# A change to a kernel

A Trainium2 kernel in Tile. Each change is traced through the code before it is run; then its result is given, and at the end why.

## The inputs

From the reference program:

~~~python
D_MODEL = 1024
BATCH = 1
SEQ = 2048
DEPTH = 1
CTX_LEN = 256
GRID_W = 64
W_CONV = D_MODEL
W_LRU = D_MODEL
LRU_BLOCKS = 8
LRU_BW = W_LRU // LRU_BLOCKS
CONV_A_WIDTH = 3
CONV_B_WIDTH = 4
LRU_C = 8.0
RMS_EPS = 1e-6
PROJ_WIDTHS = (W_CONV, W_CONV, W_CONV, W_CONV, W_LRU, W_LRU, D_MODEL, D_MODEL)
SPLIT_POINTS = tuple(int(v) for v in np.cumsum(PROJ_WIDTHS)[:-1])
D_IN = int(sum(PROJ_WIDTHS))
kernel_name = "hybrid_shortconv_rglru_dit_block"
_drawn_inputs = setup_inputs
def setup_inputs(seed: int = 0) -> dict:
    key = jax.random.key(seed)
    ks = jax.random.split(key, 20)
    f32 = jnp.float32
    nrm = lambda k, shape, s: jax.random.normal(k, shape, f32) * s
    x = nrm(ks[0], (BATCH, SEQ, D_MODEL), 1.0)
    c = nrm(ks[1], (BATCH, D_MODEL), 1.0)
    ctx = nrm(ks[2], (BATCH, CTX_LEN, D_MODEL), 1.0)
    c_ctx = nrm(ks[3], (D_MODEL,), 1.0)
    w_ada = nrm(ks[4], (DEPTH, D_MODEL, 3 * D_MODEL), D_MODEL ** -0.5)
    b_ada = nrm(ks[5], (DEPTH, 3 * D_MODEL), 0.02)
    norm_g = 1.0 + nrm(ks[6], (DEPTH, D_MODEL), 0.05)
    w_in = nrm(ks[7], (DEPTH, D_MODEL, D_IN), D_MODEL ** -0.5)
    conv3_w = nrm(ks[8], (DEPTH, CONV_A_WIDTH, W_CONV), CONV_A_WIDTH ** -0.5)
    conv4_w = nrm(ks[9], (DEPTH, CONV_B_WIDTH, W_LRU), CONV_B_WIDTH ** -0.5)
    conv4_b = nrm(ks[10], (DEPTH, W_LRU), 0.02)
    lru_wr = nrm(ks[11], (DEPTH, 2, LRU_BLOCKS, LRU_BW, LRU_BW), LRU_BW ** -0.5)
    lru_br = nrm(ks[12], (DEPTH, 2, W_LRU), 0.02)
    lru_wi = nrm(ks[13], (DEPTH, 2, LRU_BLOCKS, LRU_BW, LRU_BW), LRU_BW ** -0.5)
    lru_bi = nrm(ks[14], (DEPTH, 2, W_LRU), 0.02)
    a_pow = jax.random.uniform(ks[15], (DEPTH, 2, W_LRU), f32, 0.9, 0.999)
    base = a_pow ** (1.0 / LRU_C)
    lru_lambda = jnp.log(base) - jnp.log1p(-base)
    w_out_a = nrm(ks[16], (DEPTH, W_CONV, D_MODEL), W_CONV ** -0.5)
    w_out_b = nrm(ks[17], (DEPTH, W_LRU, D_MODEL), W_LRU ** -0.5)
    w_o = nrm(ks[18], (DEPTH, D_MODEL, D_MODEL), D_MODEL ** -0.5)
    final_g = 1.0 + nrm(ks[19], (D_MODEL,), 0.05)
    return {"x": x, "c": c, "ctx": ctx, "c_ctx": c_ctx, "w_ada": w_ada, "b_ada": b_ada,
            "norm_g": norm_g, "w_in": w_in, "conv3_w": conv3_w, "conv4_w": conv4_w,
            "conv4_b": conv4_b, "lru_wr": lru_wr, "lru_br": lru_br, "lru_wi": lru_wi,
            "lru_bi": lru_bi, "lru_lambda": lru_lambda, "w_out_a": w_out_a,
            "w_out_b": w_out_b, "w_o": w_o, "final_g": final_g}
def setup_inputs(seed=0):
    import zlib
    import numpy as np
    out = dict(_drawn_inputs(seed))
    spreads = {}
    factors = {'ctx': 10.762, 'lru_br': 26.868, 'lru_bi': 8.0}
    for name, (base, spread) in spreads.items():
        noise = np.random.default_rng([zlib.crc32(name.encode()), seed]).standard_normal(out[name].shape)
        drawn = base * np.exp(spread * noise) if base else spread * noise
        out[name] = __import__('jax').numpy.asarray(drawn.astype(out[name].dtype))
    for name, factor in factors.items():
        out[name] = (out[name] * factor).astype(out[name].dtype)
    return out
~~~

## The kernel

This version passes the check below.

~~~python
from contextlib import ExitStack
import concourse.bass as bass
import concourse.tile as tile
from concourse import mybir
from concourse._compat import with_exitstack
F32 = mybir.dt.float32
F32R = mybir.dt.float32r
AF = mybir.ActivationFunctionType
ALU = mybir.AluOpType
PSUM = bass.MemoryType.PSUM
P = 128
D = 1024
K = D // P
SEQ = 2048
CTX = 256
T = 512
NT = SEQ // T
ROW = 64
EPS = 1e-6
PARAMS = (("g", K), ("bada", 3 * K), ("w3", 3 * K), ("w4", 4 * K), ("b4", K), ("br", 2 * K),
          ("bi", 2 * K), ("lam", 2 * K), ("fg", K), ("c", K), ("cc", K))
NPAR = sum(n for _, n in PARAMS)
@with_exitstack
def trunk(ctx: ExitStack, tc: tile.TileContext, par, eye2, xT, ctxT, wada, wgate, crow, win, woa, wob, wo, lru, out):
    nc = tc.nc
    act, dve, pe = nc.scalar, nc.vector, nc.tensor
    A = act.activation
    def load(dst, src):
        nc.sync.dma_start(out=dst, in_=src)
    def stt(o, a, s, b, op0, op1, **kw):
        dve.scalar_tensor_tensor(o, a, s, b, op0=op0, op1=op1, **kw)
    M, AD, SU = ALU.mult, ALU.add, ALU.subtract
    ps = ctx.enter_context(tc.tile_pool(name="ps", bufs=6, space=PSUM))
    bd = ctx.enter_context(tc.tile_pool(name="bd", bufs=2, space=PSUM))
    cst = ctx.enter_context(tc.tile_pool(name="cst", bufs=1))
    big = ctx.enter_context(tc.tile_pool(name="big", bufs=4))
    wp = ctx.enter_context(tc.tile_pool(name="wp", bufs=2))
    def acc(name):
        return ps.tile([P, T], F32, tag="acc", name=name)
    h_dram = tc.dram_tile([2, P, K, T], F32, name="h_dram")
    pk_dram = tc.dram_tile([K, 2, P, 3, T], F32, name="pk_dram")
    yl_dram = tc.dram_tile([K, NT, P, T], F32, name="yl_dram")
    pa_dram = tc.dram_tile([K, NT, P, T], F32, name="pa_dram")
    ctx.enter_context(tc.manual_schedule())
    pr = cst.tile([P, NPAR], F32, name="pr")
    load(pr, par)
    eye = cst.tile([2, 2], F32, name="eye")
    load(eye, eye2)
    pv, o = {}, 0
    for nme, n in PARAMS:
        pv[nme] = pr[:, o:o + n]
        o += n
    def col(nme, j):
        return pv[nme][:, j:j + 1]
    ones = cst.tile([P, P], F32, name="ones")
    dve.memset(ones, 1.0)
    epsd = cst.tile([P, 1], F32, name="epsd")
    dve.memset(epsd, EPS)
    sc = cst.tile([P, K, 2], F32, name="sc")
    A(sc[:, :, 0], pv["c"], AF.Sigmoid)
    A(sc[:, :, 1], pv["cc"], AF.Sigmoid)
    dve.tensor_mul(sc[:, :, 0], sc[:, :, 0], pv["c"])
    dve.tensor_mul(sc[:, :, 1], sc[:, :, 1], pv["cc"])
    ns = cst.tile([P, 2 * K], F32, name="ns")
    hs = cst.tile([P, 2 * K], F32, name="hs")
    st = cst.tile([P, K, 2], F32, name="st")
    ab = cst.tile([P, 2, 2, K], F32, name="ab")
    gate = cst.tile([P, K], F32, name="gate")
    order = []
    for hf in range(2):
        for c in range(K):
            order += [win[4 * K + c], win[2 * K + c], win[c], win[K + c], win[3 * K + c]]
        order += [win[6 * K + d] for d in range(K)]
        order += [woa[d] for d in range(K)]
    for hf in range(2):
        order += [win[5 * K + c] for c in range(K)]
        order += [win[7 * K + d] for d in range(K)]
        order += [wob[d] for d in range(K)]
        order += [wo[d] for d in range(K)]
    raws, parts, special = {}, {}, {}
    def fetch(i):
        if i < len(order) and i not in raws:
            raws[i] = wp.tile([P, K, P], F32, tag="wr", name=f"wr{i}")
            load(raws[i], order[i])
    def split(i):
        if i >= len(order):
            return
        fetch(i)
        if i in special:
            hi, lo = special[i]()
        else:
            hi = wp.tile([P, K, P], F32R, tag="wh", name=f"wh{i}")
            lo = wp.tile([P, K, P], F32R, tag="wl", name=f"wl{i}")
        A(hi, raws[i], AF.Copy)
        dve.tensor_sub(lo, raws[i], hi)
        parts[i] = (hi, lo)
        fetch(i + 1)
    def gemm(dst, w, x, passes=(0, 1, 2), ks=range(K)):
        (wh, wl), (xh, xl) = w, x
        for j in passes:
            a, b = ((wh, xh), (wl, xh), (wh, xl))[j]
            for k in ks:
                pe.matmul(dst, a[:, k, :], b[:, k, :], start=j == 0 and k == 0, stop=j == 2 and k == K - 1)
    def unit(i, t, x, mid=None):
        a = acc(f"a{i}_{t}")
        if mid:
            gemm(a, parts[i], x[t], (0,))
            mid()
            gemm(a, parts[i], x[t], (1, 2))
        else:
            gemm(a, parts[i], x[t])
        return a
    def rsq(dst, ss, tmp):
        A(dst, ss, AF.Ln, bias=epsd, scale=1.0 / D)
        A(dst, dst, AF.Exp, scale=-0.5)
        stt(tmp, dst, -0.5 / D, dst, M, M)
        stt(tmp, ss, D * EPS, tmp, AD, M)
        stt(dst, tmp, 1.5, dst, AD, M)
    def bcast_sum(src):
        a = acc("ss")
        n = src.shape[-1]
        pe.matmul(a[:, :n], ones, src, start=True, stop=True)
        return a[:, :n]
    def pq(tag, name, dt=F32R):
        return big.tile([P, K, T], dt, tag=tag, name=name)
    def pair(tag, name):
        return [(pq(tag, f"{name}{t}h"), pq(tag, f"{name}{t}l")) for t in range(2)]
    lag = []
    def flush():
        while lag:
            lag.pop(0)()
    def put(dst, k, x):
        hi, lo = dst[0][:, k, :], dst[1][:, k, :]
        A(hi, x, AF.Copy)
        lag.append(lambda: dve.tensor_sub(lo, x, hi))
    def put_h(dst, k, x):
        hi, lo = dst[0][:, k, :], dst[1][:, k, :]
        b = ab[:, 0, 1, k:k + 1]
        A(hi, x, AF.Identity, bias=b)
        lag.append(lambda: stt(lo, x, b, hi, AD, SU))
    def mod(x, rs, k, v=0):
        stt(x, x, ab[:, v, 0, k:k + 1], rs, M, M)
    hT = pair("P", "hA")
    cxs = ExitStack()
    cx = cxs.enter_context(tc.tile_pool(name="cx", bufs=1))
    hc = cx.tile([P, K, CTX], F32, name="hc")
    xs = [pq("Q", f"xs{t}", F32) for t in range(2)]
    qt = pq("Q", "qt", F32)
    rss = [qt[:, 0, :], qt[:, 1, :], qt[:, 2, :CTX]]
    w23 = []
    def square(x, n, key, j):
        sq = qt[:, key:K:K - 1 - key, :n] if j == 0 else qt[:, 3 + 2 * (j % 2):5 + 2 * (j % 2), :n]
        A(sq, x[:, 2 * j:2 * j + 2, :], AF.Square)
        return sq
    def sums(x, n, key):
        s2 = square(x, n, key, 0)
        for j in range(1, K // 2):
            dve.tensor_add(s2, s2, square(x, n, key, j))
        dve.tensor_add(rss[key], rss[key], qt[:, K - 1, :n])
    def newton(key, n, b):
        tmp_, r = qt[:, K - 1, :n], rss[key]
        stt(tmp_, r, -0.5 / D, r, M, M)
        stt(tmp_, b, D * EPS, tmp_, AD, M)
        stt(r, tmp_, 1.5, r, AD, M)
    def hmod(t, *ks):
        for k in ks:
            mod(xs[t][:, k, :], rss[t], k)
    def hput(t, *ks):
        for k in ks:
            put_h(hT[t], k, xs[t][:, k, :])
    def los(n):
        for _ in range(n):
            lag.pop(0)()
    def rln(key, b):
        A(rss[key], b, AF.Ln, bias=epsd, scale=1.0 / D)
        A(rss[key], rss[key], AF.Exp, scale=-0.5)
    def hcmod(k):
        mod(hc[:, k, :], rss[2], k, 1)
        A(hc[:, k, :], hc[:, k, :], AF.Identity, bias=ab[:, 1, 1, k:k + 1])
    def wdest(j):
        def f():
            if not w23:
                w23.append(pq("Q", "w23"))
            return [w23[0][:, :, (2 * j + h) * P:(2 * j + h + 1) * P] for h in range(2)]
        return f
    def wdest4():
        w = pq("Q", "w4x")
        return w[:, :, 0:P], w[:, :, P:2 * P]
    special[2], special[3], special[4] = wdest(0), wdest(1), wdest4
    with tc.tile_pool(name="s0", bufs=1) as s0:
        wcs = {}
        def xload(t):
            for j in range(2):
                k = slice(j * K // 2, (j + 1) * K // 2)
                load(xs[t][:, k, :], xT[t, :, k, :])
        def wload(m, mid=None):
            wcs[m] = s0.tile([P, K, 4 * P], F32, tag="wc", name=f"wc{m}", bufs=2)
            for j in range(2):
                k = slice(j * K // 2, (j + 1) * K // 2)
                load(wcs[m][:, k, :], wada[m, :, k, :])
                if mid and j == 0:
                    xload(0)
        wload(0)
        wload(1, "x0")
        lam = pv["lam"]
        t0 = s0.tile([P, 2 * K], F32, name="t0")
        t1 = s0.tile([P, 2 * K], F32, name="t1")
        q = s0.tile([P, 2 * K], F32, name="q")
        stt(t0, lam, -1.0, lam, M, ALU.max)
        A(t0, t0, AF.Exp, scale=-1.0)
        dve.tensor_scalar(q, t0, 2.0, None, op0=AD)
        dve.reciprocal(q, q)
        dve.tensor_mul(q, q, t0)
        dve.tensor_mul(t0, q, q)
        dve.memset(t1, 1.0 / 19)
        for j in range(17, 0, -2):
            dve.tensor_mul(t1, t1, t0)
            dve.tensor_scalar(t1, t1, 1.0 / j, None, op0=AD)
        dve.tensor_mul(t1, t1, q)
        dve.tensor_scalar(q, lam, -1.0, 0.0, op0=M, op1=ALU.max)
        stt(t1, t1, 2.0, q, M, AD)
        dve.tensor_scalar(ns, t1, -8.0, None, op0=M)
        dve.tensor_scalar(hs, t1, 4.0, None, op0=M)
        rows = {}
        def matvec(m, ks=range(K)):
            if 0 in ks:
                rows[m] = acc(f"row{m}")[:2, :]
            for k in ks:
                pe.matmul(rows[m], sc[:, k, :], wcs[m][:, k, :], start=k == 0, stop=k == K - 1)
        def evac(m):
            r = rows[m]
            rows[m] = s0.tile([2, 4 * P], F32, tag="rows", name=f"rows{m}", bufs=2)
            A(rows[m], r, AF.Copy)
        def turn(m):
            mv = bd.tile([P, T], F32, tag="bd", name="mods")[:, :8].rearrange("p (a j v) -> p a j v", a=2, j=2)
            for a in range(2):
                for j in range(2):
                    q_ = (2 * a + j) * P
                    pe.matmul(mv[:, a, j, :], rows[m][:, q_:q_ + P], eye, start=True, stop=True)
            k = 2 * m
            for v in range(2):
                s_, b_ = ab[:, v, 0, k:k + 2], ab[:, v, 1, k:k + 2]
                dve.tensor_add(s_, mv[:, 0, :, v], pv["bada"][:, K + k:K + k + 2])
                dve.tensor_add(b_, mv[:, 1, :, v], pv["bada"][:, k:k + 2])
                stt(s_, s_, 1.0, pv["g"][:, k:k + 2], AD, M)
        matvec(0)
        wload(2)
        evac(0)
        sums(xs[0], T, 0)
        matvec(1, range(4))
        turn(0)
        matvec(1, range(4, 6))
        b0 = bcast_sum(rss[0])
        rln(0, b0)
        matvec(1, range(6, K))
        wload(3)
        fetch(0)
        fetch(1)
        load(hc, ctxT)
        xload(1)
        evac(1)
        newton(0, T, b0)
        matvec(2, range(5))
        turn(1)
        matvec(2, range(5, K))
        hmod(0, 0, 1)
        hput(0, 0, 1)
        hmod(0, 2, 3)
        evac(2)
        hput(0, 2, 3)
        los(4)
        matvec(3, range(4))
        turn(2)
        matvec(3, range(4, K))
        hmod(0, 4, 5)
        split(0)
        hput(0, 4, 5)
        los(2)
        split(1)
        evac(3)
        sums(hc, CTX, 2)
        aL, aG = acc("aL"), acc("aG")
        k6, k8 = range(6), range(6, K)
        def lg(p_, ks):
            for i, a in enumerate((aL, aG)):
                gemm(a, parts[i], hT[0], (p_,), ks)
        lg(0, k6)
        turn(3)
        hmod(0, 6, 7)
        hput(0, 6, 7)
        los(2)
    lg(1, k6)
    b2 = bcast_sum(rss[2])
    lg(0, k8)
    lg(1, k8)
    lg(2, range(K))
    for half in range(2):
        base = half * 7 * K
        ya = []
        with tc.tile_pool(name=f"lp{half}", bufs=1) as lp:
            def lt(tag, bufs=1, shape=(P, T), dt=F32):
                return lp.tile(list(shape), dt, tag=tag, name=tag, bufs=bufs)
            def scan(o, a, u, init):
                dve.tensor_tensor_scan(o, a, u, init, op0=M, op1=AD)
            wrs = {}
            def bd_fetch(c):
                if c < K:
                    wrs[c] = lt("br", 1, (P, 4, P))
                    load(wrs[c], lru[c])
            bd_fetch(0)
            def step(c):
                S = {}
                i0 = base + 5 * c
                def bd_split():
                    S["bw"] = lt("bh", 1, (P, 4, P), F32R), lt("bl", 1, (P, 4, P), F32R)
                    A(S["bw"][0], wrs[c], AF.Copy)
                    dve.tensor_sub(S["bw"][1], wrs[c], S["bw"][0])
                    bd_fetch(c + 1)
                def conv4(a, xc, r):
                    A(xc, a, AF.Identity, scale=col("w4", 2 * K + c), bias=col("b4", c))
                    av = a.rearrange("p (g r) -> p g r", r=r)
                    xv = xc.rearrange("p (g r) -> p g r", r=r)
                    stt(xv[:, :, 2:], av[:, :, :r - 2], col("w4", c), xv[:, :, 2:], M, AD)
                    stt(xv[:, :, 1:], av[:, :, :r - 1], col("w4", K + c), xv[:, :, 1:], M, AD)
                    stt(xv[:, :, :r - 1], av[:, :, 1:], col("w4", 3 * K + c), xv[:, :, :r - 1], M, AD)
                def split_x(xc):
                    n = xc.shape[-1]
                    xh, xl = lt("xh", 1, dt=F32R)[:, :n], lt("xl", 1, dt=F32R)[:, :n]
                    A(xh, xc, AF.Copy)
                    dve.tensor_sub(xl, xc, xh)
                    S["x"] = (xh, xl)
                def alloc_gates(t, n=T):
                    pk = lt("pk", 2, (P, 3, T))
                    S[t, 0] = [lt(x)[:, :n] for x in ("rf", "if", "af")]
                    S[t, 1] = [lt("rb")[:, :n], pk[:, 1, :n], pk[:, 0, :n]]
                    S[t] = pk
                def bdmm(t, d, n=T):
                    (bh, bl), (xh, xl) = S["bw"], S["x"]
                    S["g"] = g = []
                    p_ = bd.tile([P, T], F32, tag="bd", name="bdp") if n < T else None
                    for j in range(2):
                        if n < T:
                            q_ = p_[:, j * n:(j + 1) * n]
                        else:
                            q_ = bd.tile([P, T], F32, tag="bd", name="bdp")
                        for m, (w, v) in enumerate(((bh, xh), (bl, xh), (bh, xl))):
                            pe.matmul(q_, w[:, 2 * d + j, :], v, start=m == 0, stop=m == 2)
                        g.append(q_)
                def sig(t, d):
                    for q_, dst, b in zip(S["g"], S[t, d], ("br", "bi")):
                        A(dst, q_, AF.Sigmoid, bias=col(b, d * K + c))
                def decay(t):
                    for d in range(2):
                        r, i, a = S[t, d]
                        A(a, r, AF.Exp, scale=ns[:, d * K + c:d * K + c + 1])
                        A(r, r, AF.Tanh, scale=hs[:, d * K + c:d * K + c + 1])
                    for d in range(2):
                        A(S[t, d][0], S[t, d][0], AF.Sqrt)
                def drive(t, xc, d):
                    r, i, a = S[t, d]
                    dve.tensor_mul(i, i, xc)
                    stt(r, a, 1.0, r, AD, M)
                    dve.tensor_mul(i, i, r)
                def cx_gemm(w=None):
                    a = acc("ac")[:, :CTX]
                    for k in range(K):
                        pe.matmul(a, (raws[i0] if w is None else w)[:, k, :], hc[:, k, :], start=k == 0, stop=k == K - 1)
                    S["xcc"] = lt("xc", 2)[:, :CTX]
                    conv4(a, S["xcc"], CTX)
                    split_x(S["xcc"])
                def cx_bd():
                    alloc_gates("c", CTX)
                    for d in range(2):
                        bdmm("c", d, CTX)
                        sig("c", d)
                def cx_scan():
                    decay("c")
                    pk = S["c"]
                    drive("c", S["xcc"], 0)
                    r, i, a = S["c", 0]
                    scan(pk[:, 2, :CTX], a, i, 0.0)
                    dve.tensor_copy(st[:, c, 0:1], pk[:, 2, CTX - 1:CTX])
                    drive("c", S["xcc"], 1)
                    r, i, a = S["c", 1]
                    scan(i[:, ::-1], a[:, ::-1], i[:, ::-1], 0.0)
                    dve.tensor_copy(st[:, c, 1:2], i[:, 0:1])
                def conv_x(t, a):
                    S["xc", t] = lt("xc", 2)
                    conv4(a, S["xc", t], ROW)
                def gc(t, a):
                    S["gc", t] = lt("gc", 2)
                    A(S["gc", t], a, AF.Copy)
                def scans(t):
                    pk = S[t]
                    drive(t, S["xc", t], 0)
                    r, i, a = S[t, 0]
                    init = st[:, c, 0:1] if t == 0 else S[0][:, 2, T - 1:T]
                    scan(pk[:, 2, :], a, i, init)
                    drive(t, S["xc", t], 1)
                    if half == 0:
                        load(pk_dram[c, t], pk)
                    if t == 1:
                        dve.tensor_copy(st[:, c, 0:1], pk[:, 2, T - 1:T])
                        if half == 1:
                            for tt in (1, 0):
                                pk = S[tt]
                                init = st[:, c, 1:2] if tt else S[1][:, 1, 0:1]
                                scan(pk[:, 1, ::-1], pk[:, 0, ::-1], pk[:, 1, ::-1], init)
                                dve.tensor_add(pk[:, 2, :], pk[:, 2, :], pk[:, 1, :])
                                load(yl_dram[c, 2 + tt], pk[:, 2, :])
                            dve.tensor_copy(st[:, c, 1:2], S[0][:, 1, 0:1])
                def conv3(t, a):
                    cv = S["gc", t]
                    dve.tensor_mul(cv, a, cv)
                    y = S["y", t] = lt("cn", 2)
                    dve.tensor_scalar(y, cv, col("w3", K + c), None, op0=M)
                    cv_, yv = (z.rearrange("p (g r) -> p g r", r=ROW) for z in (cv, y))
                    stt(yv[:, :, 1:], cv_[:, :, :ROW - 1], col("w3", c), yv[:, :, 1:], M, AD)
                    stt(yv[:, :, :ROW - 1], cv_[:, :, 1:], col("w3", 2 * K + c), yv[:, :, :ROW - 1], M, AD)
                def gb(t, a):
                    dve.tensor_mul(S["y", t], S["y", t], a)
                def za(t, a):
                    sg = lt("sg", 2)
                    A(sg, a, AF.Sigmoid)
                    dve.tensor_mul(sg, sg, a)
                    dve.tensor_mul(S["y", t], S["y", t], sg)
                    flush()
                    if not ya:
                        ya.extend(pair("Q", f"ya{half}"))
                    put(ya[t], c, S["y", t])
                if half == 0 and c == 0:
                    split(2)
                    w0 = lt("pk", 2, (P, 3, T))[:, :2, :].rearrange("p a (b n) -> p (a b) n", n=P)
                    load(w0, order[0])
                    sums(xs[1], T, 1)
                    split(3)
                    load(h_dram[0], xs[0])
                    conv_x(0, aL)
                    bs = []
                    aV = unit(2, 0, hT, lambda: bs.append(bcast_sum(rss[1])))
                    b1 = bs[0]
                    A(rss[2], b2, AF.Ln, bias=epsd, scale=1.0 / D)
                    A(rss[1], b1, AF.Ln, bias=epsd, scale=1.0 / D)
                    A(rss[1], rss[1], AF.Exp, scale=-0.5)
                    A(rss[2], rss[2], AF.Exp, scale=-0.5)
                    newton(1, T, b1)
                    newton(2, CTX, b2)
                    gc(0, aG)
                    hmod(1, 0, 1)
                    hput(1, 0, 1)
                    for k in range(K):
                        hcmod(k)
                    split(4)
                    aB = unit(3, 0, hT)
                    cx_gemm(w0)
                    hmod(1, 2, 3, 4, 5, 6, 7)
                    hput(1, 2, 3, 4, 5, 6, 7)
                    bd_split()
                    aZ = unit(4, 0, hT)
                    cx_bd()
                    flush()
                    split_x(S["xc", 0])
                    load(h_dram[1], xs[1])
                    a = unit(0, 1, hT)
                    alloc_gates(0)
                    bdmm(0, 0)
                    cx_scan()
                    sig(0, 0)
                    conv3(0, aV)
                    gb(0, aB)
                    split(5)
                    conv_x(1, a)
                    a = unit(1, 1, hT)
                    bdmm(0, 1)
                    sig(0, 1)
                    split_x(S["xc", 1])
                    decay(0)
                    gc(1, a)
                    split(6)
                    za(0, aZ)
                    scans(0)
                    a = unit(2, 1, hT)
                    alloc_gates(1)
                    bdmm(1, 0)
                    sig(1, 0)
                    conv3(1, a)
                    a = unit(3, 1, hT)
                    bdmm(1, 1)
                    sig(1, 1)
                    decay(1)
                    gb(1, a)
                    a = unit(4, 1, hT)
                    scans(1)
                    za(1, a)
                    return
                if half == 0:
                    cx_gemm()
                a = unit(i0, 0, hT)
                bd_split()
                if half == 0:
                    cx_bd()
                conv_x(0, a)
                if half == 0:
                    cx_scan()
                split_x(S["xc", 0])
                flush()
                a = unit(i0, 1, hT)
                split(i0 + 2)
                conv_x(1, a)
                a = unit(i0 + 1, 0, hT)
                gc(0, a)
                alloc_gates(0)
                bdmm(0, 0)
                sig(0, 0)
                a = unit(i0 + 1, 1, hT)
                bdmm(0, 1)
                split(i0 + 3)
                gc(1, a)
                sig(0, 1)
                split_x(S["xc", 1])
                decay(0)
                a = unit(i0 + 2, 0, hT)
                conv3(0, a)
                scans(0)
                a = unit(i0 + 2, 1, hT)
                alloc_gates(1)
                bdmm(1, 0)
                split(i0 + 4)
                sig(1, 0)
                conv3(1, a)
                a = unit(i0 + 3, 0, hT)
                bdmm(1, 1)
                sig(1, 1)
                decay(1)
                gb(0, a)
                a = unit(i0 + 3, 1, hT)
                split(i0 + 5)
                gb(1, a)
                scans(1)
                a = unit(i0 + 4, 0, hT)
                za(0, a)
                a = unit(i0 + 4, 1, hT)
                split(i0 + 6)
                za(1, a)
            for c in range(K):
                step(c)
            flush()
        if half == 0:
            cxs.close()
        with tc.tile_pool(name=f"op{half}", bufs=1) as op:
            sgs, rst, xps = {}, {}, {}
            def xfetch(n):
                if half == 0 and n < 16:
                    xps[n] = op.tile([P, 2, T], F32, tag="xp", name=f"xp{n}", bufs=3)
                    load(xps[n], xT[2 + n % 8 // 4, :, 2 * (n % 4):2 * (n % 4) + 2, :])
            xfetch(0)
            xfetch(1)
            i0 = base + 5 * K
            for n in range(2 * K):
                d, t = n // 2, n % 2
                a = unit(i0 + d, t, hT)
                if t:
                    split(i0 + d + 2)
                s = sgs[d, t] = op.tile([P, T], F32, tag="sm", name="sm", bufs=16)
                A(s, a, AF.Sigmoid)
                if half == 0 and n < 8:
                    tt, x = 2 + n // 4, xps.pop(n)
                    if n % 4 == 0:
                        rst[tt] = op.tile([P, T], F32, tag=f"ss{tt}", name=f"ss{tt}")
                    for j in range(2):
                        if n % 4 == 0 and j == 0:
                            A(rst[tt], x[:, 0, :], AF.Square)
                        else:
                            A(x[:, j, :], x[:, j, :], AF.Square)
                            dve.tensor_add(rst[tt], rst[tt], x[:, j, :])
                    xfetch(n + 2)
                if half == 0 and n in (8, 10):
                    tt = 2 + (n - 8) // 2
                    rsq(rst[tt], bcast_sum(rst[tt]), op.tile([P, T], F32, tag="tm", name="tm2"))
            if half == 0:
                hN = pair("P", "hB")
            i0 = base + 6 * K
            for n in range(2 * K):
                d, t = n // 2, n % 2
                a = unit(i0 + d, t, ya)
                if t:
                    split(i0 + d + 2)
                s = sgs[d, t]
                dve.tensor_mul(s, s, a)
                load(pa_dram[d, 2 * half + t], s)
                if half == 0 and n < 8:
                    x, tt = xps.pop(8 + n), n // 4
                    for j in range(2):
                        k = 2 * (n % 4) + j
                        mod(x[:, j, :], rst[2 + tt], k)
                        put_h(hN[tt], k, x[:, j, :])
                    flush()
                    xfetch(n + 10)
        if half == 0:
            hT = hN
    bp = ctx.enter_context(tc.tile_pool(name="bp", bufs=1))
    tail = []
    def w4(name):
        return bp.tile([P, 2, T], F32, tag="w4", name=name, bufs=8)
    def tmp(name):
        return bp.tile([P, T], F32, tag="tp", name=name, bufs=7)
    LAST = ((1, 0, T), (0, 0, T // 2), (0, T // 2, T // 2))
    lds, ldq = [], []
    for half in (1, 0):
        h2 = slice(2 * half, 2 * half + 2)
        lds += [yl_dram[d, h2].rearrange("t p n -> p t n") for d in range(K)]
        lds += [pa_dram[d, h2].rearrange("t p n -> p t n") for d in range(K)]
        if half == 1:
            lds += [xT[h2, :, d, :].rearrange("t p n -> p t n") for d in range(K)]
        else:
            lds += [xT[t, :, 2 * j:2 * j + 2, n:n + m] for t, n, m in LAST for j in range(4)]
    def ld_fetch():
        if lds:
            src = lds.pop(0)
            x = bp.tile([P, 2, T], F32, tag="ld", name="ld", bufs=2)[:, :, :src.shape[-1]]
            load(x, src)
            ldq.append(x)
    def ld():
        x = ldq.pop(0)
        ld_fetch()
        return x
    def norm_out(zt, ss, n, dsts):
        rsq(ss, bcast_sum(ss), tmp("tm3")[:, :n])
        out_jobs = []
        for d in range(K):
            def job(d=d):
                z = zt(d)
                stt(z, z, col("fg", d), ss, M, M)
                if dsts(d):
                    load(*dsts(d))
            out_jobs.append(job)
        return out_jobs
    for half in (1, 0):
        base = 14 * K + (1 - half) * 4 * K
        yb = pair("Q" if half else "P", f"yb{half}")
        if half == 1:
            ld_fetch()
            cb = w4("cb")
            cv = cb.rearrange("p t n -> p (t n)")
            sb = w4("sb")
            sv = sb.rearrange("p t n -> p (t n)")
            load(cv, crow.broadcast_to([P, D]))
            A(sv, cv, AF.Sigmoid)
            dve.tensor_mul(cv, cv, sv)
        for c in range(K):
            if half == 1:
                wg = w4("wg").rearrange("p t n -> p (t n)")
                load(wg, wgate[c])
            yl = ld()
            for t in range(2):
                a = unit(base + c, t, hT)
                if t:
                    split(base + c + 2)
                flush()
                s = tmp("sz")
                A(s, a, AF.Sigmoid)
                dve.tensor_mul(s, s, a)
                dve.tensor_mul(s, s, yl[:, t, :])
                put(yb[t], c, s)
                if half == 1 and t == 0:
                    stt(wg, wg, 1.0, cv, M, M, accum_out=gate[:, c:c + 1])
                if tail:
                    tail.pop(0)()
        flush()
        while tail:
            tail.pop(0)()
        if half == 1:
            dve.tensor_add(gate, gate, pv["bada"][:, 2 * K:])
        sgs, pks = {}, {}
        def pk_fetch(n):
            if half == 1 and n < 2 * K:
                pks[n] = [tmp("pk") for _ in range(3)]
                for j in range(3):
                    load(pks[n][j], pk_dram[n // 2, 1 - n % 2, :, j, :])
        pk_fetch(0)
        i0 = base + K
        for n in range(2 * K):
            d, t = n // 2, n % 2
            if t == 0:
                sgs[d] = w4("smb")
            a = unit(i0 + d, t, hT)
            if t:
                split(i0 + d + 2)
            A(sgs[d][:, t, :], a, AF.Sigmoid)
            if half == 1:
                pk_fetch(n + 1)
                ab_, ub, hf = pks.pop(n)
                dve.tensor_tensor_scan(ub[:, ::-1], ab_[:, ::-1], ub[:, ::-1], st[:, d, 1:2], op0=M, op1=AD)
                dve.tensor_copy(st[:, d, 1:2], ub[:, 0:1])
                dve.tensor_add(hf, hf, ub)
                load(yl_dram[d, 1 - t], hf)
        mg = pair("P" if half else "Q", f"mg{half}")
        i0 = base + 2 * K
        for d in range(K):
            pa = ld()
            for t in range(2):
                a = unit(i0 + d, t, yb)
                if t:
                    split(i0 + d + 2)
                flush()
                s = tmp("mgt")
                dve.tensor_mul(s, sgs[d][:, t, :], a)
                dve.tensor_add(s, s, pa[:, t, :])
                put(mg[t], d, s)
        flush()
        i0 = base + 3 * K
        zs = {}
        if half == 1:
            hT = pair("Q", "hC")
            hxs = {}
            def hx_fetch(n):
                if n < 2 * K:
                    hxs[n] = tmp("hx")
                    load(hxs[n], h_dram[n // K, :, n % K, :])
            ssq = [tmp(f"ssq{t}") for t in range(2)]
            hx_fetch(0)
            hx_fetch(1)
            for d in range(K):
                xt = ld()
                z = zs[d] = w4("z")
                for t in range(2):
                    n = 2 * d + t
                    a = unit(i0 + d, t, mg)
                    if t:
                        split(i0 + d + 2)
                    stt(z[:, t, :], a, gate[:, d:d + 1], xt[:, t, :], M, AD)
                    flush()
                    hx = hxs.pop(n)
                    put_h(hT[n // K], n % K, hx)
                    hx_fetch(n + 2)
                    if d == 0:
                        A(ssq[t], z[:, t, :], AF.Square)
                    else:
                        s = tmp("sqt")
                        A(s, z[:, t, :], AF.Square)
                        dve.tensor_add(ssq[t], ssq[t], s)
            flush()
            def start(t, zs=zs, ssq=ssq):
                tail.extend(norm_out(
                    lambda d: zs[d][:, t, :], ssq[t], T,
                    lambda d: (out[d, :, (2 + t) * T:(3 + t) * T], zs[d][:, t, :])))
            tail.append(lambda: (start(0), start(1)))
        else:
            for j in range(K):
                def dest(j=j):
                    if "w" not in zs:
                        zs["w"] = [pq("P", f"wo{n}") for n in range(4)]
                    q_ = slice((j % 4) * P, (j % 4 + 1) * P)
                    return [zs["w"][2 * h + j // 4][:, :, q_] for h in range(2)]
                if j >= 2:
                    special[i0 + j] = dest
            for t, n0, n in LAST:
                ss = tmp("ss")[:, :n]
                sl = slice(n0, n0 + n)
                for d in range(K):
                    if d % 2 == 0:
                        xt = ld()
                        if n0 == 0:
                            zs[t, d // 2] = w4("z")
                    z = zs[t, d // 2][:, d % 2, sl]
                    a = acc("ao")[:, :n]
                    gemm(a, parts[i0 + d], [v[:, :, sl] for v in mg[t]])
                    if t:
                        split(i0 + d + 2)
                    stt(z, a, gate[:, d:d + 1], xt[:, d % 2, :], M, AD)
                    if d == 0:
                        A(ss, z, AF.Square)
                    else:
                        s = tmp("sqt")[:, :n]
                        A(s, z, AF.Square)
                        dve.tensor_add(ss, ss, s)
                    if tail:
                        tail.pop(0)()
                def begin(t=t, n0=n0, n=n, ss=ss, sl=sl):
                    tail.extend(norm_out(
                        lambda d: zs[t, d // 2][:, d % 2, sl], ss, n,
                        lambda d: d % 2 and (
                            out[d - 1:d + 1, :, t * T + n0:t * T + n0 + n].rearrange("d p n -> p d n"),
                            zs[t, d // 2][:, :, sl])))
                tail.append(begin)
            while tail:
                tail.pop(0)()
def kernel(**inputs):
    import numpy as _np
    import concourse.bacc as _bacc
    import concourse.tile as _tile
    from concourse import mybir as _mybir
    from concourse.bass_utils import run_bass_kernel_spmd as _run
    g = {k: _np.asarray(v) for k, v in inputs.items()}
    def cols(v):
        return v.reshape(-1, P).T
    def blocks(w):
        return w.reshape(K, P, -1, P).transpose(2, 1, 0, 3)
    par = _np.concatenate([cols(v) for v in (
        g["norm_g"], g["b_ada"], g["conv3_w"], g["conv4_w"], g["conv4_b"], g["lru_br"], g["lru_bi"],
        g["lru_lambda"], g["final_g"], g["c"], g["c_ctx"])], axis=1)
    wa = g["w_ada"][0]
    ss = wa[:, :2 * D].reshape(K, P, 2, 4, 2 * P)[:, :, ::-1].transpose(3, 1, 0, 2, 4).reshape(4, P, K, 4 * P)
    lw = _np.stack([g["lru_wr"][0], g["lru_wi"][0]], axis=1)
    feed = {
        "par": par,
        "eye2": _np.eye(2, dtype=_np.float32),
        "xT": g["x"][0].reshape(NT, T, K, P).transpose(0, 3, 2, 1),
        "ctxT": g["ctx"][0].reshape(CTX, K, P).transpose(2, 1, 0),
        "wada": ss,
        "wgate": wa[:, 2 * D:].T.reshape(K, P, D),
        "crow": g["c"].reshape(1, D),
        "win": blocks(g["w_in"][0]),
        "woa": blocks(g["w_out_a"][0]),
        "wob": blocks(g["w_out_b"][0]),
        "wo": blocks(g["w_o"][0]),
        "lru": lw.transpose(2, 3, 0, 1, 4).reshape(K, P, 4, P),
    }
    feed = {k: _np.ascontiguousarray(v) for k, v in feed.items()}
    nc = _bacc.Bacc("TRN2", target_bir_lowering=False, num_devices=1)
    args = [nc.dram_tensor(k, v.shape, _mybir.dt.from_np(v.dtype), kind="ExternalInput").ap()
            for k, v in feed.items()]
    o = nc.dram_tensor("outT", (K, P, SEQ), F32, kind="ExternalOutput").ap()
    with _tile.TileContext(nc) as tc:
        trunk(tc, *args, o)
    r = _run(nc, [feed], core_ids=[0])
    y = r.results[0]["outT"]
    return _np.ascontiguousarray(y.reshape(D, SEQ).T).reshape(1, SEQ, D)
~~~

## The check

Each version is built for the chip and then run in the instruction-level simulator with its race detector on. The run must end, and the outputs must be finite and agree with the reference within bounds. A version can fail by a data race, a semaphore race, a deadlock, NaN or inf, wrong values, a read of memory that it has not written, or a refusal by the build. The simulator fills memory that was never written with NaN and refuses most reads of bytes that still belong to an earlier tile. Tile gives a tile its slot at its first write; tiles of one tag take their slots in the order in which the code first writes them, while other ready work may be reordered; a deadlock over slots is found when the kernel is built. The race detector takes semaphore waits and drains, with what follows from them, as order. Queue order serves between TensorE's matmuls and transposes, except in the row-tile case below; on another engine it does not order a compute instruction's write after an earlier compute instruction's read, whatever the distance. It also counts as data races, when nothing orders them, two engines on one PSUM bank and 32-partition quadrant, reads included; two matmuls from different row tiles of one tiling mode into one bank and quadrant; and two Pool instructions in which different Q7 cores both read or both write the same 16 partitions, the cores being counted from each operand's start partition. A wait on an engine's compute instruction covers its earlier compute instructions. Most reads of SBUF or PSUM bytes last written under another tensor's name are refused, padding included.

## Change 1, to the kernel above

~~~diff
--- before.py
+++ after.py
@@ -331,8 +331,10 @@
                     S["x"] = (xh, xl)
                 def alloc_gates(t, n=T):
                     pk = lt("pk", 2, (P, 3, T))
-                    S[t, 0] = [lt(x)[:, :n] for x in ("rf", "if", "af")]
-                    S[t, 1] = [lt("rb")[:, :n], pk[:, 1, :n], pk[:, 0, :n]]
+                    r = [lt(x) for x in ("rf", "if", "af", "rb")] if n == T or c else \
+                        [lt(x, 2) for x in ("sg", "sg", "cn", "cn")]
+                    S[t, 0] = [x[:, :n] for x in r[:3]]
+                    S[t, 1] = [r[3][:, :n], pk[:, 1, :n], pk[:, 0, :n]]
                     S[t] = pk
                 def bdmm(t, d, n=T):
                     (bh, bl), (xh, xl) = S["bw"], S["x"]
@@ -365,7 +367,7 @@
                     a = acc("ac")[:, :CTX]
                     for k in range(K):
                         pe.matmul(a, (raws[i0] if w is None else w)[:, k, :], hc[:, k, :], start=k == 0, stop=k == K - 1)
-                    S["xcc"] = lt("xc", 2)[:, :CTX]
+                    S["xcc"] = lt("xc" if c else "gc", 2)[:, :CTX]
                     conv4(a, S["xcc"], CTX)
                     split_x(S["xcc"])
                 def cx_bd():
@@ -374,7 +376,6 @@
                         bdmm("c", d, CTX)
                         sig("c", d)
                 def cx_scan():
-                    decay("c")
                     pk = S["c"]
                     drive("c", S["xcc"], 0)
                     r, i, a = S["c", 0]
@@ -419,15 +420,20 @@
                     stt(yv[:, :, :ROW - 1], cv_[:, :, 1:], col("w3", 2 * K + c), yv[:, :, :ROW - 1], M, AD)
                 def gb(t, a):
                     dve.tensor_mul(S["y", t], S["y", t], a)
-                def za(t, a):
-                    sg = lt("sg", 2)
+                def zs(t, a):
+                    sg = S["sg", t] = lt("sg", 2)
                     A(sg, a, AF.Sigmoid)
+                def zp(t, a):
+                    sg = S["sg", t]
                     dve.tensor_mul(sg, sg, a)
                     dve.tensor_mul(S["y", t], S["y", t], sg)
                     flush()
                     if not ya:
                         ya.extend(pair("Q", f"ya{half}"))
                     put(ya[t], c, S["y", t])
+                def za(t, a):
+                    zs(t, a)
+                    zp(t, a)
                 if half == 0 and c == 0:
                     split(2)
                     w0 = lt("pk", 2, (P, 3, T))[:, :2, :].rearrange("p a (b n) -> p (a b) n", n=P)
@@ -436,6 +442,7 @@
                     split(3)
                     load(h_dram[0], xs[0])
                     conv_x(0, aL)
+                    bd_split()
                     bs = []
                     aV = unit(2, 0, hT, lambda: bs.append(bcast_sum(rss[1])))
                     b1 = bs[0]
@@ -455,7 +462,6 @@
                     cx_gemm(w0)
                     hmod(1, 2, 3, 4, 5, 6, 7)
                     hput(1, 2, 3, 4, 5, 6, 7)
-                    bd_split()
                     aZ = unit(4, 0, hT)
                     cx_bd()
                     flush()
@@ -464,31 +470,33 @@
                     a = unit(0, 1, hT)
                     alloc_gates(0)
                     bdmm(0, 0)
+                    decay("c")
+                    conv_x(1, a)
+                    sig(0, 0)
+                    split(5)
                     cx_scan()
-                    sig(0, 0)
                     conv3(0, aV)
                     gb(0, aB)
-                    split(5)
-                    conv_x(1, a)
                     a = unit(1, 1, hT)
                     bdmm(0, 1)
                     sig(0, 1)
                     split_x(S["xc", 1])
+                    split(6)
                     decay(0)
                     gc(1, a)
-                    split(6)
-                    za(0, aZ)
-                    scans(0)
                     a = unit(2, 1, hT)
                     alloc_gates(1)
                     bdmm(1, 0)
                     sig(1, 0)
+                    scans(0)
                     conv3(1, a)
                     a = unit(3, 1, hT)
                     bdmm(1, 1)
                     sig(1, 1)
+                    zs(0, aZ)
                     decay(1)
                     gb(1, a)
+                    zp(0, aZ)
                     a = unit(4, 1, hT)
                     scans(1)
                     za(1, a)
@@ -501,6 +509,7 @@
                     cx_bd()
                 conv_x(0, a)
                 if half == 0:
+                    decay("c")
                     cx_scan()
                 split_x(S["xc", 0])
                 flush()
~~~

### Trace

1. Hunks in order.
 - `alloc_gates`: for `n == CTX` and `c == 0`, the gates come from `sg, sg, cn, cn` (two slots each) instead of `rf, if, af, rb`.
 - `cx_gemm`: at `c == 0`, `xcc` uses tag `gc` (2 slots) instead of `xc`.
 - `cx_scan`: `decay("c")` is removed. It is called before `cx_scan()` in the general step, and after `bdmm(0, 0)` in step 0.
 - `za` splits into `zs` (sigmoid into `S["sg", t]`) and `zp` (products, flush, put).
 - Step 0: `bd_split` is earlier; `conv_x(1, a)` and `sig(0, 0)` precede `cx_scan`; `split(5)` and `split(6)` move; `scans(0)` now follows `sig(1, 0)`; `zs(0)`/`zp(0)` come late.

2. Names. `zs` inside `step` is a local function, while the dict `zs = {}` belongs to `trunk` and is used after all steps. `za` closes over the one in `step`, so the two never meet. `S["sg", t]` collides with no other key. `S["g"]` is set by `bdmm(0, 0)`, and neither `decay("c")` nor `conv_x` touches it before `sig(0, 0)`.

3. Borrowed gates. The list gives r[0]=sg1, r[1]=sg2, r[2]=cn1, r[3]=cn2. Direction 0 is (sg1, sg2, cn1); direction 1 is (cn2, pk2[1], pk2[0]). `sig("c",0)` writes sg1 and sg2; `sig("c",1)` writes cn2 and pk2[1]; `decay("c")` writes cn1 and pk2[0], then overwrites the two `r`. Does it matter that cn2 is written before cn1? Two slots exist and nothing in `cn` is live, so both get one. All accesses are `[:, :256]`, written before read under the same tile. `cx_scan` reads `a` only after `decay("c")`, in both paths.

4. Release of the borrowed slots. `conv3(0, aV)` writes cn3 after `cx_scan()`. `conv3(1, a)` writes cn4, later still. `zs(0, aZ)` writes sg3 after `cx_scan`; `zs(1)` takes sg4. Each new first write stands after the last reader of the tile it replaces. Step 1 then has sg5 waiting on `zp(0)`, which is already in the code above it.

5. `gc` and `xc` in step 0. gc1 is `S["gc",0]`, gc2 is `xcc`, and both are live until `cx_scan` and `conv3(0)`. gc3 is first written by `gc(1, a)`, after both. `xc` holds xc1 (t=0) and xc2 (t=1), so `conv_x(1, a)` may run before `cx_scan` without needing the context's slot. `scans(0)` still reads xc1. Step 1's `xcc` (xc3) needs xc1, whose last reader `scans(0)` precedes it.

6. `pk`: w0 is pk1, context pk2, t=0 pk3, t=1 pk4. pk3 is first written by `sig(0,1)`, when `cx_gemm(w0)` has read pk1. pk4 is first written by `sig(1,1)`, after `cx_scan` has finished with pk2. Step 1's pk5 needs pk3 and therefore its store to `pk_dram`; `scans(1)` also reads pk3, earlier.

7. The moved `scans(0)`. `alloc_gates(1)` makes rf2, if2, af2 and rb2 in one-slot tags, and `sig(1, 0)` writes rf2 and if2 before `scans(0)` has been emitted. Can this block for ever? rf1 and if1 are released by `drive(0, ...)` and the forward scan, on VectorE. What do those need? `sig(0,0)`, `sig(0,1)` and `decay(0)`, all ahead of `sig(1,0)` on ScalarE; `st` from `cx_scan`; xc1. VectorE work ahead of them includes the subtractions of `split_x(S["xc", 1])` and `split(6)`, each fed by an earlier ScalarE copy. Nothing of `scans(0)` waits on ScalarE after `sig(1,0)`, or on TensorE. So ScalarE stalls and then goes on.

8. Does a first write ahead of the old tile's last reader build? `fetch(7)` inside `split(6)` is not such a case: it takes the slot of `raws[6]`, whose last reader is that `split`'s subtraction, while `raws[5]` keeps its own slot until `cx_gemm()` of step 1 has read it. The waits of step 7 form no cycle, and later values do not alias, because the slot changes hands only after the reads.

9. `fetch(7)` waits on the sync queue only until `split(6)`'s subtraction frees the slot of `raws[6]`; the store of pk3 stands behind it. Does anything before step 1's `cx_gemm` need a later load or store? pk4 takes pk2's slot, and ya's slots depend on `load(h_dram[1], xs[1])`, issued earlier. `split(5)` fetches 6 into the slot of `raws[4]`, read by `split(4)`. No cycle through the queue.

10. PSUM. The `acc` tiles in order: aL 1, aG 2, b2 3, aV 4, b1 5, aB 6, ac 7, aZ 8, then 9 to 13 for t=1, and step 1's ac 14. With six slots, 12 needs aB (read by `gb(0)`) and 14 needs aZ, now read by `zp(0)` before `unit(4,1)`. All readers come first. `bd`: `bdmm(1,0)` needs the tiles evacuated by `sig(0,1)`; `bdmm(1,1)` needs `sig(1,0)`, which waits only on step 7's chain. Live tiles occupy separate banks.

11. Weights. `split(5)` replaces part 0 after `unit(0,1)`; `split(6)` replaces part 1 after `unit(1,1)`. The early `bd_split` reads `wrs[0]`, loaded by `bd_fetch(0)`; the load of `lru[1]` into the single `br` slot waits for both reads. bh1/bl1 stay until `bdmm(1,1)`, before step 1 rewrites them.

12. `ya`: `zp(0)` now makes the pair after `unit(3,1)`. ya0h is written by its put; ya0l is written by the lagged subtraction, flushed in `zp(1)`. ya1 follows `unit(4,1)`, the last reader of w4x. The general step's `za` does the old sequence, and its `decay("c")` directly before `cx_scan()` equals the old placement. No tag gains a buffer, so space does not grow.

13. Arithmetic per value is unchanged; only order and storage differ. The Trainium skill warns that the DRAIN after each VectorE op does not make a same-engine read-after-write safe; here the semaphores are generated from the tile accesses, which are all visible slices. The riskiest new access is the `sig(1, 0)` write into the one-slot `rf`/`if` ahead of `scans(0)`; it closes because `drive` in `scans(0)` needs only `decay(0)` and earlier. A pass is expected.

Verdict before the run: it passes the check (chance of passing: 86 in 100).

### Result

The version passed the check.

## Why change 1 passed

A near version deadlocked:

~~~text
DeadlockException: Deadlock detected!
Tile wr7_694 (needed by I-695, InstDMACopy from kernel.py::29) is waiting for a slot of tag 'wr' of pool 'wp' (bufs=2); all of that tag's slots are held by wr5_460, wr6_633.
Tile xc_622 (needed by I-623, InstActivation from kernel.py::320) is waiting for a slot of tag 'xc' (without tag= or offset=, a tile's tag is its name) of pool 'lp0' (bufs=2); all of that tag's slots are held by xc_387, xc_496.
Tile bdp_676 (needed by I-677, InstMatmult from kernel.py::349) is waiting for a slot of tag 'bd' of pool 'bd' (bufs=2); all of that tag's slots are held by bdp_608, bdp_612.
[cut]
~~~

From that version to this one:

~~~diff
--- before.py
+++ after.py
@@ -368,5 +368,5 @@
                     for k in range(K):
                         pe.matmul(a, (raws[i0] if w is None else w)[:, k, :], hc[:, k, :], start=k == 0, stop=k == K - 1)
-                    S["xcc"] = lt("xc", 2)[:, :CTX]
+                    S["xcc"] = lt("xc" if c else "gc", 2)[:, :CTX]
                     conv4(a, S["xcc"], CTX)
                     split_x(S["xcc"])
~~~

The riskiest place is `conv_x(1, a)`, now ahead of `cx_scan()` in step 0. Tag `xc` has two slots, and `S["xc", 0]` keeps one until `scans(0)`. The line `lt("xc" if c else "gc", 2)` puts the context tile elsewhere, so `conv_x(1, a)` gets the free `xc` slot; `gc` has room because `gc(1, a)` comes after `cx_scan()` and `conv3(0, aV)`.

The near version differs only in that line: `xcc` is in `xc`. Its message has `xc_622` waiting while `xc_387` and `xc_496` hold both slots, likely `S["xc", 0]`, `xcc` and the tile of `conv_x(1, a)`. The Activation of that `conv4` waits for a slot; its `stt` calls wait for the Activation; `cx_scan()`, last reader of `xcc`, stands behind them on VectorE. `sig(0, 0)` is stuck behind on ScalarE, so `bdp_608` and `bdp_612` likely stay held. `wr7_694` is likely a consequence too.

Before the change `cx_scan()` came ahead of `conv_x(1, a)` and freed `xcc`'s slot. Two rules decide it together: slots are taken at first write in code order, which is the check's, and `tc.manual_schedule()` keeps each engine's instructions in the written order, so `cx_scan()` cannot pass the waiting `stt` calls; the message shows the two-slot limit.

On a chip. No chip run of this version is shown, and a pass in the simulator leaves that open.

The trace in hindsight. Step 5 decided it: "without needing the context's slot" is exactly what the near version lacked. Step 7's early `sig(1, 0)` write also closes, and the pass settles that doubt for the build. Step 10 is false in "12 needs aB" and "14 needs aZ": the message counts a wait only when "all of that tag's slots are held", so any freed one of six serves; its closing order still holds. Step 13 named the `rf`/`if` write as riskiest, whereas the demonstrated danger was the `xc` slot.

To carry over. When a first write is moved ahead of the last reader of an older tile in the same tag, count the tag's live tiles at that point and check that the release does not queue behind the moved write.
